# A change to a kernel

A Trainium2 kernel in raw Bass. Each change is traced through the code before it is run; then its result is given, and at the end why.

## The inputs

From the reference program:

~~~python
D_MODEL = 1024
BATCH = 1
SEQ = 256
DEPTH = 2
HEAD_DIM = 64
MIX_WIDTH = D_MODEL
MOBA_HEADS = 6
MLSTM_HEADS = 4
SWA_Q_HEADS = 6
SWA_KV_HEADS = 2
MOBA_WIDTH = MOBA_HEADS * HEAD_DIM
MLSTM_WIDTH = MLSTM_HEADS * HEAD_DIM
SWA_Q_WIDTH = SWA_Q_HEADS * HEAD_DIM
SWA_KV_WIDTH = SWA_KV_HEADS * HEAD_DIM
MOBA_BLOCK = 256
MOBA_TOPK = 3
MOBA_Q_CHUNK = 64
MLSTM_CHUNK = 64
CONV_WIDTH = 4
SWA_WINDOW = 128
ROPE_THETA = 10000.0
D_FF = 4 * D_MODEL
NORM_EPS = 1e-6
IN_SPLITS = (MOBA_WIDTH, MOBA_WIDTH, MOBA_WIDTH, SWA_Q_WIDTH, SWA_KV_WIDTH, SWA_KV_WIDTH, 2 * MLSTM_WIDTH, MLSTM_WIDTH, MLSTM_WIDTH, MLSTM_HEADS, MLSTM_HEADS)
IN_WIDTH = sum(IN_SPLITS)
RET_HEADS = D_MODEL // 128
RET_QK_DIM = 64
RET_V_DIM = 128
RET_QK = RET_HEADS * RET_QK_DIM
RET_V = RET_HEADS * RET_V_DIM
CHUNK = 128
ROPE_BASE = 10000.0
POOL_WINDOWS = (2, 4, 8, 16)
POOL_GROUPS = len(POOL_WINDOWS)
POOL_DIM = D_MODEL // 2
POOL_GROUP_DIM = POOL_DIM // POOL_GROUPS
N_BRANCH = 2
N_MOD = 6
def setup_inputs(seed=0):
    out = dict(first_inputs(seed))
    for name, value in second_inputs(seed + 1).items():
        if name != "x":
            out[name + "_2"] = value
    return out
def setup_inputs(seed=0):
    import zlib
    import numpy as np
    out = dict(_drawn_inputs(seed))
    spreads = {}
    factors = {'conv_b': 4.173,
     'igate_b': 35.783,
     'mlstm_norm': 4.624,
     'moba_q_norm': 8.0,
     'moba_k_norm': 8.0,
     'swa_q_norm': 8.0,
     'swa_k_norm': 8.0,
     'swa_sinks': 3.728,
     'b_ada_2': 8.0,
     'norm1_2': 8.0,
     'pool_scale_2': 6.306,
     'norm2_2': 8.0,
     'final_norm_2': 8.151}
    for name, (base, spread) in spreads.items():
        noise = np.random.default_rng([zlib.crc32(name.encode()), seed]).standard_normal(out[name].shape)
        drawn = base * np.exp(spread * noise) if base else spread * noise
        out[name] = __import__('jax').numpy.asarray(drawn.astype(out[name].dtype))
    for name, factor in factors.items():
        out[name] = (out[name] * factor).astype(out[name].dtype)
    return out
~~~

## The kernel

This version passes the check below. Parts that the changes do not touch are left out, as marked.

~~~python
from contextlib import ExitStack
import concourse.bass as bass
from concourse import mybir
F32 = mybir.dt.float32
F32R = mybir.dt.float32r
ACT = mybir.ActivationFunctionType
ALU = mybir.AluOpType
AX = mybir.AxisListType.X
ds = bass.ds
P = 128
D = 1024
S = 256
KT = D // P
LAYERS = 2
SLOTS = 4
EPS = 1e-6
HD = 64
# ... lines 18 to 20 left out
A_UNITS = A_PROJ + A_OUT + A_UP + A_DOWN // 4
# ... lines 22 to 29 left out
B_UNITS = B_PROJ + B_RET + B_POOL + B_OUT + B_FFN + B_FFO // 4
B_Q, B_K, B_V, B_G, B_PIN, B_ARET, B_APOOL = 0, 4, 8, 16, 24, 28, 36
FFO_PARTS = (6, 6, 5, 5)
FFO_AT = (0, 6, 12, 17)
# ... lines 34 to 43 left out
def shape_constants():
# ... lines 45 to 57 left out
    ang = t.astype(f)[None, :] * inv[p % (HD // 2)][:, None]
# ... lines 59 to 66 left out
    for h in range(4):
        c[h, K_SEL + h * P:K_SEL + (h + 1) * P] = 1.0
        c[h, K_PAIR + h * HD:K_PAIR + (h + 1) * HD] = 1.0
# ... lines 70 to 78 left out
        self.eng, self.sem, self.base, self.n = eng, sem, base, 0
# ... lines 80 to 85 left out
    def link(self, ins):
        self.wait(self.done(ins))
def program(nc, consts, x, ln1, w_in, conv_w, conv_b, igate_b, fgate_b, mlstm_norm, moba_q_norm, moba_k_norm,
# ... lines 89 to 92 left out
    with ctx:
        def sb(name, shape, dt=F32, stack=ctx):
            return stack.enter_context(nc.sbuf_tensor(name, shape, dt))
        def sem(name):
            return ctx.enter_context(nc.semaphore(name))
# ... lines 98 to 104 left out
        y_hi = sb("y_hi", [P, KT, S], F32R)
        y_lo = sb("y_lo", [P, KT, S], F32R)
# ... lines 107 to 115 left out
        lgate = sb("lgate", [4, 2])
        ones4 = sb("ones4", [4, S])
        sinkrow = sb("sinkrow", [1, 12])
        sink = sb("sink", [P, 12])
# ... lines 120 to 125 stand in the diff
        ssq = sb("ssq", [P, S])
        spare = sb("spare", [P, 2])
        wgrp = sb("wgrp", [P, LAYERS * 4, P])
        with ExitStack() as first:
# ... lines 130 to 149 left out
        with ExitStack() as mix_a:
# ... lines 151 to 162 left out
            rv = sb("rv", [P, 2, 512], F32, mix_a)
            rr = sb("rr", [P, 2, 512], F32, mix_a)
            r_tmp = sb("r_tmp", [P, 512], F32, mix_a)
            st_mx = sb("st_mx", [P, 2, 2], F32, mix_a)
            st_nb = sb("st_nb", [P, 2, 2], F32, mix_a)
            st_den = sb("st_den", [P, 2, 2], F32, mix_a)
            st_es = sb("st_es", [P, 2, 2], F32, mix_a)
            st_rec = sb("st_rec", [P, 2, 2], F32, mix_a)
# ... lines 171 to 174 left out
            marg = sb("marg", [P, 2, 384], F32, mix_a)
            mw = sb("mw", [P, 2, 384], F32, mix_a)
        with ExitStack() as mix_b:
            projb = sb("projb", [P, 44, S], F32, mix_b)
            vtokb = sb("vtokb", [P, 4, 4, P], F32, mix_b)
# ... lines 180 to 185 stand in the diff
        blk = con[:, K_BLK:K_BLK + P]
        rotm = con[:, K_ROT:K_ROT + P]
        swpm = con[:, K_SWP:K_SWP + P]
        cos = con[:, K_COS:K_COS + S]
# ... lines 190 to 192 left out
        acc = ctx.enter_context(nc.psum_tensor("acc", [P, SLOTS, 512], F32))
        mx = ctx.enter_context(nc.psum_tensor("mx", [P, 4, 512], F32))
# ... lines 195 to 197 left out
        slab_used = sem("slab_used")
        acc_free = sem("acc_free")
# ... lines 200 to 226 left out
        chain_a = sem("chain_a")
        chain_b = sem("chain_b")
        chain_up = sem("chain_up")
        chain_ffn = sem("chain_ffn")
        chain_ret = sem("chain_ret")
# ... lines 232 to 238 stand in the diff
        f_abs = sem("f_abs"); f_ln = sem("f_ln"); f_M = sem("f_M"); f_G = sem("f_G"); f_E = sem("f_E")
        f_bc = sem("f_bc"); f_bcsb = sem("f_bcsb"); f_uc = sem("f_uc"); f_ucsb = sem("f_ucsb")
        f_exp = sem("f_exp"); ml_v = sem("ml_v"); ml_ln = sem("ml_ln"); ml_rs = sem("ml_rs")
# ... lines 242 to 248 stand in the diff
        b_rot = sem("b_rot"); b_rope = sem("b_rope"); b_vt = sem("b_vt"); b_vsb = sem("b_vsb")
        b_s = sem("b_s"); b_p = sem("b_p"); b_ret = sem("b_ret"); b_sq = sem("b_sq"); b_ss = sem("b_ss")
        b_r = sem("b_r"); b_y = sem("b_y"); b_gx = sem("b_gx"); b_ax = sem("b_ax")
        b_pool = sem("b_pool"); b_grp = sem("b_grp"); b_z = sem("b_z"); b_mrg = sem("b_mrg")
# ... lines 253 to 260 left out
        def _(sp):
# ... lines 262 to 280 left out
            for n, v in enumerate((moba_q_norm, moba_k_norm, swa_q_norm, swa_k_norm)):
                for half in range(2):
                    sp.dma_start(rows[100 + 2 * n:102 + 2 * n, 1, half * HD:(half + 1) * HD], v).then_inc(s_rows, 16)
# ... lines 284 to 341 left out
        def _(pool):
            nc.gpsimd.memset(raw[:, 0:2], 0.0).then_inc(lo_ready, SLOTS)
            nc.gpsimd.memset(ada_acc[:, 0, 2:4], 0.0).then_inc(slab_used, SLOTS)
            nc.gpsimd.memset(ada_acc[:, 0, 6:8], 0.0).then_inc(ada_sum, 2)
            nc.gpsimd.memset(ada_acc[:, 0, 8:10], 0.0).then_inc(g_used, 2)
# ... lines 347 to 359 left out
        def _(act):
            def split(Q, js=(0, 1, 2, 3), kts=(KT,) * 4):
                for j in js:
                    act.wait_ge(landed[j], Q * 16 + 16)
                    act.wait_ge(slab_used, Q * 4 + j + 1)
                    nc.scalar.activation(w_hi[:, j, 0:kts[j]], raw[:, j, 0:kts[j]], ACT.Copy).then_inc(hi_ready, 1)
            def norm_squares(v, x0):
                for kt in range(KT):
# ... lines 368 to 370 left out
                    nc.scalar.activation(tmp4[:, kt % 4], xT[:, kt], ACT.Square).then_inc(n_sq, 1)
                act.wait_ge(n_var, v + 1)
                rsqrt_seed(rstd[:], var[:], n_ln, n_rs, v)
            def norm_scaled(v, x0, ready, gain, early, late):
                def hi(kt):
# ... lines 376 to 378 left out
                    nc.scalar.activation(h_hi[:, kt, 0:S], xT[:, kt], ACT.Copy, scale=gain(kt)).then_inc(n_hi, 1)
                def square(kt):
                    if kt >= 4:
                        act.wait_ge(n_acc, v * KT + kt - 3)
                    nc.scalar.activation(tmp4[:, kt % 4], xT[:, kt], ACT.Square).then_inc(n_sq, 1)
# ... lines 384 to 394 left out
                rsqrt_seed(rstd[:], var[:], n_ln, n_rs, v)
            def rsqrt_seed(r, x, ln_done, done, n):
                nc.scalar.activation(r, x, ACT.Ln).then_inc(ln_done, 1)
                act.wait_ge(ln_done, n + 1)
                nc.scalar.activation(r, r, ACT.Exp, scale=-0.5).then_inc(done, 1)
# ... lines 400 to 408 left out
            with act.Fori(0, LAYERS) as l:
                q0 = l * A_QUADS
                u0 = l * A_UNITS + KT
                def split_one(i):
                    split(q0 + i // 4, (i % 4,))
                def values(b):
                    act.wait_ge(v_t, l * 3 + b + 1)
                    nc.scalar.activation(vtok[:, b].rearrange("p a n -> p (a n)"), mx[:, 3 if b else 2], ACT.Copy).then_inc(v_sb, 1)
                def head_square(g):
                    act.wait_ge(acc_free, u0 + (12, 14, 16, 21, 23)[g])
                    if g == 0:
                        act.wait_ge(ml_ss, l + 1)
                    if g >= 2:
                        act.wait_ge(qk_ss, l * 5 + g - 1)
# ... lines 423 to 432 stand in the diff
                        act.wait_ge(ml_nd, l * 4 + h - 1)
                    nc.scalar.activation(mw[:, h % 2], marg[:, h % 2], ACT.Exp, scale=-1.0).then_inc(ml_w, 1)
                norm_scaled(l * 2, l * A_UNITS, (nxa_ready, l + 1), lambda k: nx_a[:, k:k + 1], lambda: split(q0, (0, 1, 2)),
# ... lines 436 to 439 left out
                nc.scalar.activation(g_e[:], g_a[:], ACT.Exp).then_inc(f_exp, 1)
                act.wait_ge(f_exp, l + 1)
                nc.scalar.activation(g_a[:], g_e[:], ACT.Ln, bias=1.0).then_inc(f_ln, 1)
# ... lines 443 to 445 left out
                nc.scalar.activation(g_E[:], g_G[:], ACT.Exp, scale=-1.0).then_inc(f_E, 1)
                split_one(9)
                for n in range(2):
                    act.wait_ge(f_bc, l * 3 + n + 1)
                    nc.scalar.activation(mbc[:, 2 * n:2 * n + 2].rearrange("p h t -> p (h t)"), mx[:, 1 + n],
                                         ACT.Copy).then_inc(f_bcsb, 1)
                split_one(10)
                act.wait_ge(f_bc, l * 3 + 3)
                nc.scalar.activation(ebc, mx[:, 0], ACT.Copy).then_inc(f_bcsb, 1)
# ... lines 455 to 457 left out
                act.wait_ge(acc_free, u0 + 8)
# ... lines 459 to 472 left out
                nc.scalar.activation(sqq[:, 0], mh, ACT.Square).then_inc(ml_sq, 1)
                split_one(19)
                act.wait_ge(ml_v, l + 1)
                rsqrt_seed(rr[:, 0], rv[:, 0], ml_ln, ml_rs, l)
# ... lines 477 to 497 left out
                nc.scalar.activation(skswap[:], mx[:, 3, 0:S], ACT.Copy).then_inc(swp_sb, 1)
                def exps(h):
                    i = h % 2
                    act.wait_ge(at_nb, l * 12 + h + 1)
# ... lines 502 to 524 stand in the diff
                    for j in range(4):
                        split(q0 + 9 + it, (j,))
                        act.wait_ge(acc_free, u0 + 32 + it * 4 + j + 1)
                        nc.scalar.activation(u_hi[:, ds(it * 4 + j, 1)], tmp4[:, j % 2].unsqueeze(1), ACT.Square).then_inc(u_hi_ready, 1)
                with act.Fori(17, A_QUADS) as q:
                    split(q0 + q)
            with act.Fori(0, LAYERS) as l:
                q0 = l * B_QUADS + LAYERS * A_QUADS
                u0 = l * B_UNITS + LAYERS * A_UNITS + KT
# ... lines 534 to 539 left out
                def values(g):
                    act.wait_ge(b_vt, l * 4 + g + 1)
                    nc.scalar.activation(vtokb[:, g].rearrange("p a n -> p (a n)"), mx[:, 2 + g % 2], ACT.Copy).then_inc(b_vsb, 1)
# ... lines 543 to 551 left out
                for q in range(4):
# ... lines 553 to 555 left out
                    nc.scalar.activation(sqb[:], mx[:, 2], ACT.Square).then_inc(b_sq, 1)
# ... lines 557 to 559 left out
                    rsqrt_seed(rb[:], bv[:], b_ln, b_rs, l * 4 + q)
                    if q == 0:
                        act.wait_ge(acc_free, u0 + 24)
# ... lines 563 to 569 left out
                act.wait_ge(acc_free, u0 + B_PROJ)
# ... lines 571 to 577 left out
                norm_scaled(l * 2 + 5, u0 + 56, (g_ready, l + LAYERS + 1), lambda k: lv[:, 16 + k:17 + k],
                            lambda: split(q0 + 16, (0, 1)), lambda: split(q0 + 16, (2, 3)))
                nc.scalar.preload_act_table(ACT.Silu)
                with act.Fori(0, 11) as it:
                    for i in range(2):
                        act.wait_ge(g_scaled, l * 22 + it * 2 + i + 1)
                        nc.scalar.activation(tmp4[:, i], tmp4[:, i], ACT.Silu, bias=shift_w[:, 2 * i:2 * i + 1]).then_inc(g_exp, 1)
                        split(q0 + 17 + it, (2 * i, 2 * i + 1))
                with act.Fori(28, B_QUADS) as q:
                    split(q0 + q, kts=FFO_PARTS)
# ... lines 588 to 590 left out
        def _(dve):
            V = nc.vector
            def refine(c, r, x, t, wait=True):
                c.link(V.tensor_tensor(t, r, r, ALU.mult))
                c.link(V.scalar_tensor_tensor(t, t, -0.5, x, ALU.mult, ALU.mult))
                m = c.done(V.scalar_tensor_tensor(r, t, 1.5, r, ALU.add, ALU.mult))
                if wait:
                    c.wait(m)
            def norm_rstd(c, v, wait=True):
                for k in range(KT):
                    dve.wait_ge(n_sq, v * KT + k + 1)
                    if k:
                        dve.wait_ge(n_acc, v * KT + k)
                        V.tensor_tensor(ssq[:], ssq[:], tmp4[:, k % 4], ALU.add).then_inc(n_acc, 1)
# ... lines 605 to 607 left out
                V.tensor_scalar(var[:], mx[:, 0, 0:S], D * EPS, None, ALU.add).then_inc(n_var, 1)
                dve.wait_ge(n_rs, v + 1)
                refine(c, rstd[:], var[:], rs_tmp[:], wait)
# ... lines 611 to 621 left out
            def ada_products(l, a, slot, turn):
# ... lines 623 to 626 left out
                for k in range(1, KT):
                    ins = V.scalar_tensor_tensor(ada_acc[:, slot], ada[:, slot, k], cact[:, k:k + 1], ada_acc[:, slot],
                                                 ALU.mult, ALU.add)
# ... lines 630 to 633 left out
            def ada_columns(l, a, slot):
                e = l * ADA + a
                dve.wait_ge(ada_col, e + 1)
                V.tensor_tensor(modT[:, ds(e * 2, 2)], mx[:, 3, 2 * slot:2 * slot + 2],
# ... lines 638 to 643 stand in the diff
                V.tensor_copy(xT[:, 2 * b:2 * b + 2].rearrange("p k t -> p (k t)"), mx[:, b]).then_inc(acc_free, 2)
            dve.wait_ge(boot_t, 5)
            boot.link(V.tensor_copy(vecT[:], acc[:, 0, 0:VECS]))
            boot.link(V.tensor_scalar(vecT[:, 0:V_C], vecT[:, 0:V_C], float(D) ** 0.5, None, ALU.mult))
            boot.link(V.tensor_scalar(vecT[:, V_MLN:VECS], vecT[:, V_MLN:VECS], float(HD) ** 0.5, None, ALU.mult))
            V.tensor_copy(nx_a[:], vecT[:, V_LN1:V_LN1 + KT]).then_inc(nxa_ready, 1)
            dve.wait_ge(boot_t, 6)
            boot.link(V.tensor_copy(sink[:], acc[:, 1, 0:12]))
            dve.wait_ge(boot_a, 1)
            dve.wait_ge(s_small, 48)
            with dve.Fori(0, LAYERS) as l:
# ... lines 655 to 662 left out
                c.done(V.tensor_copy(lsink[:], sink[:, ds(l * 6, 6)]))
# ... lines 664 to 666 left out
                u0 = l * A_UNITS + KT
                def to_sbuf(*slabs):
                    for i in slabs:
                        dve.wait_ge(slab_used, (q0 + i // 4) * 4 + i % 4 + 1 + SLOTS)
                        if i < 2:
                            V.tensor_tensor((gi, gf)[i][:], acc[0:4, i, 0:S], rstd[0:4], ALU.mult).then_inc(acc_free, 1)
                        else:
                            V.tensor_tensor(proj[:, A_ORDER[i]], acc[:, i % 4, 0:S], rstd[:], ALU.mult).then_inc(acc_free, 1)
                def convolve(j):
                    for k in range(4):
                        src = proj[:, C_XQK + k]
                        w = lambda tap: lv[:, 20 + tap * 4 + k:21 + tap * 4 + k]
                        if j == 0:
                            marks[k] = c.done(V.tensor_scalar(cv[:, k], src, w(3), lv[:, 16 + k:17 + k], ALU.mult, ALU.add))
                        else:
                            c.wait(marks[k])
                            ins = V.scalar_tensor_tensor(cv[:, k, j:], src[:, 0:S - j], w(3 - j), cv[:, k, j:],
                                                         ALU.mult, ALU.add)
                            if j < 3 or k < 3:
                                marks[k] = c.done(ins)
                            else:
                                ins.then_inc(cv_ready, 1)
                                dve.wait_ge(cv_ready, l + 1)
                groups = QK_GROUPS
# ... lines 691 to 703 stand in the diff
                                                     ALU.mult, ALU.mult)
                    ins.then_inc(qk_n, 1)
                    dve.wait_ge(qk_n, l * 5 + g + 1)
                def rope(g):
                    pair = proj[:, groups[g]:groups[g] + 2]
                    dve.wait_ge(qk_n, l * 5 + g + 1)
# ... lines 710 to 713 left out
                    V.tensor_tensor(pair, pair, rot[:].rearrange("p (c t) -> p c t", c=2), ALU.add).then_inc(qk_rope, 1)
                    dve.wait_ge(qk_rope, l * 5 + g + 1)
                def arguments(h):
# ... lines 717 to 720 left out
                    V.scalar_tensor_tensor(marg[:, i, 0:S], mbc[:, h], nucol[:, h:h + 1], con[:, K_MT:K_MT + S],
                                           ALU.add, ALU.add)
                    V.scalar_tensor_tensor(marg[:, i, S:384], mbc[:, h, P:S], nucol[:, 4 + h:5 + h], con[:, K_MT:K_MT + P],
                                           ALU.add, ALU.add).then_inc(ml_arg, 1)
                    dve.wait_ge(ml_arg, l * 4 + h + 1)
                def weigh(h):
                    dve.wait_ge(ml_s, l * 4 + h + 1)
                    dve.wait_ge(ml_w, l * 4 + h + 1)
                    V.scalar_tensor_tensor(mw[:, h % 2], mx[:, h % 2, 0:384], HD ** -0.5, mw[:, h % 2],
# ... lines 730 to 732 left out
                to_sbuf(0, 1)
                dve.wait_ge(acc_free, u0 + 2)
                c.done(V.tensor_scalar(gi[:], gi[:], lgate[:, 0:1], None, ALU.add))
                c.link(V.tensor_scalar(gf[:], gf[:], lgate[:, 1:2], None, ALU.add))
                V.scalar_tensor_tensor(g_a[:], gf[:], -1.0, gf[:], ALU.mult, ALU.min).then_inc(f_abs, 1)
                dve.wait_ge(f_abs, l + 1)
                to_sbuf(2)
                dve.wait_ge(f_ln, l + 1)
                c.link(V.scalar_tensor_tensor(gf[:], gf[:], 0.0, g_a[:], ALU.min, ALU.subtract))
                c.link(V.tensor_tensor_scan(g_F[:], ones4[:], gf[:], 0.0, ALU.mult, ALU.add))
# ... lines 743 to 745 left out
                V.tensor_tensor(g_G[:], g_F[:], g_M[:], ALU.add).then_inc(f_G, 1)
                dve.wait_ge(f_G, l + 1)
                to_sbuf(3, 4, 5)
                V.tensor_copy(nx_a[:], vecT[:, ds(l * KT + V_LN1 + KT, KT)]).then_inc(nxa_ready, 1)
                c.done(V.scalar_tensor_tensor(nx[:, 0:KT], modT[:, KT:2 * KT], 1.0, vecT[:, V_N1:V_N1 + KT], ALU.add, ALU.mult))
                V.tensor_copy(nx[:, KT:], modT[:, 0:KT]).then_inc(nx_ready, 1)
                dve.wait_ge(acc_free, u0 + 6)
# ... lines 753 to 755 left out
                to_sbuf(6)
                convolve(2)
                to_sbuf(7)
# ... lines 759 to 764 left out
                to_sbuf(8, 9)
                weigh(0)
                to_sbuf(10)
                arguments(2)
                weigh(1)
                to_sbuf(11)
# ... lines 771 to 773 left out
                to_sbuf(12)
                dve.wait_ge(ml_nd, l * 4 + 4)
                dve.wait_ge(f_bcsb, l * 3 + 3)
                c.link(V.scalar_tensor_tensor(r_tmp[:], mx[:, 3], -1.0, ebc, ALU.mult, ALU.max))
                c.link(V.tensor_tensor(r_tmp[:], mx[:, 3], r_tmp[:], ALU.max))
                to_sbuf(13)
                c.link(V.reciprocal(r_tmp[:], r_tmp[:]))
                to_sbuf(14)
                c.link(V.tensor_tensor(mh, mx[:, 2], r_tmp[:], ALU.mult))
# ... lines 783 to 786 left out
                to_sbuf(15)
                dve.wait_ge(ml_ss, l + 1)
                V.tensor_scalar(rv[:, 0], mx[:, 0], HD * EPS, None, ALU.add).then_inc(ml_v, 1)
                dve.wait_ge(ml_v, l + 1)
                to_sbuf(16)
                dve.wait_ge(ml_rs, l + 1)
                refine(c, rr[:, 0], rv[:, 0], r_tmp[:])
                for k in range(2):
                    c.link(V.scalar_tensor_tensor(mh[:, k * S:(k + 1) * S], mh[:, k * S:(k + 1) * S], lv[:, 36 + k:37 + k],
                                                  rr[:, 0, k * S:(k + 1) * S], ALU.mult, ALU.mult))
                mh2 = mh.rearrange("p (c t) -> p c t", c=2)
# ... lines 798 to 817 stand in the diff
                rope(3)
                rope(4)
                def maxima(h):
# ... lines 821 to 823 left out
                    if h >= 2:
                        dve.wait_ge(at_e, l * 12 + h - 1)
                    V.tensor_tensor(sm[:, i], mx[:, i, 0:384], con[:, mask:mask + 384], ALU.add).then_inc(at_m, 1)
                    dve.wait_ge(at_m, l * 12 + h + 1)
                    c.done(V.tensor_reduce(st_mx[:, i, 0:1], sm[:, i, 0:P], AX, ALU.max))
                    c.link(V.tensor_reduce(st_mx[:, i, 1:2], sm[:, i, P:384], AX, ALU.max))
                    if h >= 6:
                        ins = V.tensor_scalar(st_nb[:, i], st_mx[:, i], -HD ** -0.5, lnegsink[:, h - 6:h - 5], ALU.mult, ALU.min)
                    else:
                        ins = V.tensor_scalar(st_nb[:, i], st_mx[:, i], -HD ** -0.5, None, ALU.mult)
                    ins.then_inc(at_nb, 1)
                    dve.wait_ge(at_nb, l * 12 + h + 1)
# ... lines 836 to 852 stand in the diff
                maxima(1)
                for h in range(12):
                    probabilities(h)
# ... lines 856 to 862 left out
                dve.wait_ge(slab_used, (q0 + 7) * 4 + 4 + SLOTS)
                for k in range(KT):
                    V.tensor_tensor(xT[:, k], acc[:, k // 2, k % 2 * S:(k % 2 + 1) * S], xT[:, k], ALU.add).then_inc(acc_free, 1)
                norm_scaled(l * 2 + 1, lambda k: lv[:, 8 + k:9 + k])
                with dve.Fori(0, 4) as it:
                    for half in range(2):
                        a = it * 2 + half
                        def low(j):
# ... lines 871 to 873 left out
                            V.tensor_tensor(u_lo[:, ds(unit, 1)], tmp4[:, 2 + j % 2:3 + j % 2], u_hi[:, ds(unit, 1)].bitcast(F32),
                                            ALU.subtract).then_inc(u_ready, 1)
                        ada_products(l, a, half, it)
                        for j in range(4):
                            i = j % 2
                            unit = it * 8 + half * 4 + j
                            dve.wait_ge(slab_used, (q0 + 8) * 4 + unit + 1 + SLOTS)
                            if j == 0:
                                dve.wait_ge(chain_n, l * 6 + 6)
                            V.scalar_tensor_tensor(tmp4[:, i], acc[:, j, 0:S], 0.0, rstd[:], ALU.max, ALU.mult).then_inc(acc_free, 1)
                            if j >= 1:
                                low(j - 1)
                            dve.wait_ge(acc_free, u0 + 32 + unit + 1)
# ... lines 887 to 889 left out
                with dve.Fori(0, 2) as it:
                    for n in range(4):
# ... lines 892 to 896 left out
                        dve.wait_ge(slab_used, (q0 + 16 + it * 4 + n) * 4 + 4 + SLOTS)
                        V.tensor_tensor(xT[:, k], acc[:, n, 0:S].unsqueeze(1), xT[:, k], ALU.add).then_inc(acc_free, 1)
# ... lines 899 to 902 left out
            with dve.Fori(0, LAYERS) as l:
                c = Chain(dve, chain_b, l * CHAIN_B)
                q0 = l * B_QUADS + LAYERS * A_QUADS
                u0 = l * B_UNITS + LAYERS * A_UNITS + KT
                dve.wait_ge(acc_free, u0)
# ... lines 908 to 911 left out
                V.scalar_tensor_tensor(lv[:, 16:24], lm[:, 32:40], 1.0, vecT[:, ds(l * 8 + V_N2, 8)], ALU.add, ALU.mult).then_inc(g_ready, 1)
                def unit_out(to, i, j):
                    V.tensor_copy(shift_w[:, j:j + 1], acc[:, j, S:S + 1])
                    V.tensor_tensor(to, acc[:, j, 0:S].unsqueeze(1), rstd[:].unsqueeze(1), ALU.mult).then_inc(chain_ev, 1)
                    dve.wait_ge(chain_ev, l * B_PROJ + i + 1)
                    V.tensor_scalar(to, to, shift_w[:, j:j + 1], None, ALU.add).then_inc(acc_free, 1)
                with dve.Fori(0, 4) as it:
                    for j in range(4):
                        if j == 0:
                            dve.wait_ge(chain_n, l * 8 + 16)
                        dve.wait_ge(slab_used, (q0 + it) * 4 + j + 1 + SLOTS)
                        unit_out(projb[:, ds(it * 4 + j, 1)], it * 4 + j, j)
                def to_sbuf(*chunks):
                    for i in chunks:
                        dve.wait_ge(slab_used, (q0 + i // 4) * 4 + i % 4 + 1 + SLOTS)
                        unit_out(projb[:, i:i + 1], i, i % 4)
                dve.wait_ge(acc_free, u0 + 16)
                def rope2(g):
# ... lines 930 to 934 left out
                    V.tensor_tensor(pair, pair, r3, ALU.add).then_inc(b_rope, 1)
# ... lines 936 to 945 left out
                def mean_squares(q):
                    dve.wait_ge(b_ss, l * 4 + q + 1)
                    V.tensor_scalar(bv[:], mx[:, 3], 1.0 / P, EPS, ALU.mult, ALU.add).then_inc(b_r, 1)
                    dve.wait_ge(b_r, l * 4 + q + 1)
                def gated(q):
                    g2 = projb[:, B_G + 2 * q:B_G + 2 * q + 2].rearrange("p c t -> p (c t)")
                    dve.wait_ge(b_rs, l * 4 + q + 1)
                    refine(c, rb[:], bv[:], b_tmp[:])
                    c.link(V.tensor_tensor(rb[:], mx[:, 2], rb[:], ALU.mult))
                    dve.wait_ge(b_gx, l + 1)
                    c.link(V.tensor_tensor(rb[:], rb[:], g2, ALU.mult))
                    r3 = rb[:].rearrange("p (c t) -> p c t", c=2)
                    c.link(V.tensor_copy(y_hi[:, 2 * q:2 * q + 2], r3))
                    V.tensor_tensor(y_lo[:, 2 * q:2 * q + 2], r3, y_hi[:, 2 * q:2 * q + 2].bitcast(F32),
                                    ALU.subtract).then_inc(b_y, 1)
                    dve.wait_ge(b_y, l * 4 + q + 1)
                def pooled(g):
                    src = projb[:, B_PIN + g]
                    c.link(V.tensor_copy(pad[:, 0, 16:], src))
                    for n in range(g + 1):
                        a, b = n % 2, 1 - n % 2
                        step = 1 << n
                        c.link(V.tensor_tensor(pad[:, b, 16:], pad[:, a, 16:], pad[:, a, 16 - step:16 + S - step], ALU.add))
# ... lines 969 to 977 left out
                to_sbuf(16)
                rope2(2)
                to_sbuf(17)
                rope2(3)
                to_sbuf(18)
                decayed(0)
                decayed(1)
                to_sbuf(19, 20)
                for q in range(4):
                    mean_squares(q)
                    to_sbuf(21 + 4 * q, 22 + 4 * q)
# ... lines 989 to 997 stand in the diff
                        pooled(2 * q - 4)
                        pooled(2 * q - 3)
                to_sbuf(*range(37, 44))
# ... lines 1001 to 1008 left out
                with dve.Fori(0, 2) as it:
                    for j in range(4):
                        k = ds(it * 4 + j + B_ARET, 1)
                        dve.wait_ge(b_ax, l * 2 + 1)
                        dve.wait_ge(slab_used, (q0 + 11 + it) * 4 + j + 1 + SLOTS)
                        V.tensor_tensor(projb[:, k], acc[:, j, 0:S].unsqueeze(1), projb[:, k], ALU.mult).then_inc(acc_free, 1)
                for j in range(4):
# ... lines 1016 to 1019 left out
                    dve.wait_ge(slab_used, (q0 + 13) * 4 + j + 1 + SLOTS)
                    V.tensor_tensor(ap2, acc[:, j].rearrange("p (c t) -> p c t", c=2), ap2, ALU.mult).then_inc(acc_free, 1)
                    dve.wait_ge(acc_free, u0 + B_PROJ + B_RET + j + 1)
                    e.link(V.tensor_tensor(ap2, ap2, ar2, ALU.add))
                    e.link(V.tensor_copy(y_hi[:, 2 * j:2 * j + 2], ap2))
                    V.tensor_tensor(y_lo[:, 2 * j:2 * j + 2], ap2, y_hi[:, 2 * j:2 * j + 2].bitcast(F32),
                                    ALU.subtract).then_inc(b_mrg, 1)
                    dve.wait_ge(b_mrg, l * 4 + j + 1)
                for j in range(8):
                    dve.wait_ge(slab_used, (q0 + 14) * 4 + j + 1 + SLOTS)
                    V.scalar_tensor_tensor(xT[:, j], acc[:, j % 4, 0:S], lm[:, 16 + j:17 + j], xT[:, j], ALU.mult,
                                           ALU.add).then_inc(acc_free, 1)
                dve.wait_ge(g_ready, l + LAYERS + 1)
                norm_scaled(l * 2 + 5, lambda k: lv[:, 16 + k:17 + k], lm[:, 24:32])
                with dve.Fori(0, 11) as it:
                    for i in range(2):
# ... lines 1036 to 1041 left out
                        dve.wait_ge(slab_used, (q0 + 16 + it) * 4 + 2 * i + 1 + SLOTS)
                        V.tensor_copy(shift_w[:, 2 * i:2 * i + 1], acc[:, 2 * i, S:S + 1])
                        V.tensor_tensor(gate, acc[:, 2 * i, 0:S], rstd[:], ALU.mult).then_inc(g_scaled, 1)
                        dve.wait_ge(slab_used, (q0 + 16 + it) * 4 + 2 * i + 2 + SLOTS)
                        V.tensor_copy(shift_w[:, 2 * i + 1:2 * i + 2], acc[:, 2 * i + 1, S:S + 1])
                        e.link(V.tensor_tensor(up, acc[:, 2 * i + 1, 0:S], rstd[:], ALU.mult))
                        dve.wait_ge(g_exp, l * 22 + unit + 1)
                        V.scalar_tensor_tensor(up, up, shift_w[:, 2 * i + 1:2 * i + 2], gate, ALU.add, ALU.mult).then_inc(acc_free, 2)
                        dve.wait_ge(acc_free, u0 + 64 + unit * 2 + 2)
                        e.link(V.tensor_copy(u_hi[:, to], tmp4[:, 2 + i:3 + i]))
                        V.tensor_tensor(u_lo[:, to], tmp4[:, 2 + i:3 + i], u_hi[:, to].bitcast(F32),
                                        ALU.subtract).then_inc(g_used, 1)
                c = Chain(dve, chain_nx, l)
                c.done(V.scalar_tensor_tensor(nx[:, 0:KT], modT[:, ds(l * MOD + MOD + KT, KT)], 1.0,
                                              vecT[:, ds(l * KT + V_N1 + KT, KT)], ALU.add, ALU.mult))
                V.tensor_copy(nx[:, KT:], modT[:, ds(l * MOD + MOD, KT)]).then_inc(nx_ready, 1)
                for n in range(8):
                    dve.wait_ge(slab_used, (q0 + 27 + n) * 4 + 4 + SLOTS)
                    V.scalar_tensor_tensor(xT[:, n], acc[:, n % 4, 0:S], lm[:, 40 + n:41 + n], xT[:, n], ALU.mult,
                                           ALU.add).then_inc(acc_free, 1)
# ... lines 1062 to 1065 left out
            for b in range(4):
                dve.wait_ge(fin_t, b + 1)
                V.tensor_copy(raw[:, b // 2, b % 2 * 4:(b % 2 + 1) * 4].rearrange("p k n -> p (k n)"), acc[:, b]).then_inc(fin_sb, 1)
        @block.tensor
        def _(pe):
# ... lines 1071 to 1073 left out
            def slab(Q, j, rhs_hi, rhs_lo, outp, first=True, last=True, kts=KT, lhs=None, before=None):
                pe.wait_ge(lo_ready, Q * 4 + j + 1 + SLOTS)
                for k in range(kts):
                    if before:
                        before(k)
                    wh, wl = (w_hi[:, j, k], w_lo[:, j, k]) if lhs is None else lhs(k)
                    mm(outp, wh, rhs_hi(k), start=first and k == 0, stop=False)
                    mm(outp, wh, rhs_lo(k), start=False, stop=False)
                    ins = mm(outp, wl, rhs_hi(k), start=False, stop=last and k == kts - 1)
                return ins
# ... lines 1084 to 1086 left out
            def dense(q, n, rhs, unit0, ready, width=S):
                with pe.Fori(0, n) as it:
                    pe.wait_ge(*ready)
                    for j in range(4):
                        pe.wait_ge(acc_free, unit0 + it * 4 + j + 1)
                        slab(q + it, j, lambda k: rhs[0][:, k], lambda k: rhs[1][:, k], acc[:, j, 0:width]).then_inc(slab_used, 1)
# ... lines 1093 to 1109 left out
            nc.tensor.transpose(acc[:, 0, P:VECS], rows[0:VECS - P, 1], con[0:VECS - P, K_ID:K_ID + VECS - P]).then_inc(boot_t, 1)
            pe.wait_ge(s_small, 48)
            mm(acc[:, 1, 0:12], one[0:1, :], sinkrow[:], start=True, stop=True).then_inc(boot_t, 1)
            pe.wait_ge(boot_v, 4)
            with pe.Fori(0, LAYERS) as l:
                q0 = l * A_QUADS
                u0 = l * A_UNITS + KT - SLOTS
                def project(*slabs):
                    for i in slabs:
                        pe.wait_ge(acc_free, u0 + i + 1)
                        slab(q0 + i // 4, i % 4, h_hi_of, h_lo_of, acc[:, i % 4, 0:S],
                             before=(lambda k: pe.wait_ge(h_ready, l * 16 + k + 1)) if i == 0 else None).then_inc(slab_used, 1)
                def values(b):
                    pe.wait_ge(acc_free, u0 + SLOTS + (10, 18, 24)[b])
                    if b == 0:
                        pe.wait_ge(f_bcsb, l * 3 + 2)
                    if b == 1:
                        pe.wait_ge(ml_y, l + 1)
# ... lines 1128 to 1135 left out
                def sums(g):
                    pe.wait_ge(qk_sq, l * 5 + g + 1)
                    if g >= 1:
                        pe.wait_ge(qk_r, l * 5 + g)
                    else:
                        pe.wait_ge(ml_v, l + 1)
                    mm(mx[:, 0], blk, sqq[:, g % 2], start=True, stop=True).then_inc(qk_ss, 1)
                def partners(g):
                    pe.wait_ge(qk_n, l * 5 + g + 1)
# ... lines 1145 to 1230 left out
                def out_slab(w, half):
                    k = W_ORDER[w]
                    pe.wait_ge(lo_ready, (q0 + 6) * 4 + w + 1 + SLOTS)
                    if w == 0:
                        pe.wait_ge(ml_y, l + 1)
                        pe.wait_ge(acc_free, u0 + A_PROJ + SLOTS)
                    if w >= 2:
                        pe.wait_ge(at_y, l * 12 + 2 * (w - 1))
                    for n in range(4 * half, 4 * half + 4):
                        o = acc[:, n // 2, n % 2 * S:(n % 2 + 1) * S]
                        mm(o, w_hi[:, w % 4, n], y_hi[:, k], start=w == 0 and n % 2 == 0, stop=False)
                        mm(o, w_hi[:, w % 4, n], y_lo[:, k], start=False, stop=False)
                        ins = mm(o, w_lo[:, w % 4, n], y_hi[:, k], start=False, stop=w == KT - 1 and n % 2 == 1)
                    if half:
                        ins.then_inc(slab_used, 1)
                def at_scores(h):
                    i, b = h % 2, h % 2 * HD
# ... lines 1248 to 1251 left out
                    if h < 6:
                        q, key = proj[b:b + HD, C_MQ + h // 2], proj[b:b + HD, C_MK + h // 2]
                    else:
                        g = h - 6
                        q = proj[b:b + HD, C_SQ + g // 2]
                        key = proj[b:b + HD, C_SK] if g // 3 * HD == b else skswap[b:b + HD]
# ... lines 1258 to 1262 left out
                for h in range(12):
                    i, b = h % 2, h % 2 * HD
# ... lines 1265 to 1267 left out
                    if h >= 1:
                        pe.wait_ge(at_pt, l * 12 + h)
                    else:
                        pe.wait_ge(swp_sb, l + 1)
                    for n, a in enumerate((0, P, 2 * P)):
                        ins = nc.tensor.transpose(mx[:, 2, a:a + P], pr[:, i, a:a + P], ident)
                    ins.then_inc(at_t, 1)
                    out_slab((h + 1) // 2, (h + 1) % 2)
                    pe.wait_ge(at_pt, l * 12 + h + 1)
                    if h >= 2:
                        pe.wait_ge(at_y, l * 12 + h - 1)
                    if h < 6:
                        v = lambda t: vtok[:, 1 + h // 4, 2 * (h // 2 % 2) + t, b:b + HD]
                    else:
                        v = lambda t: vtok[:, 2, 2 + t, (h - 6) // 3 * HD:(h - 6) // 3 * HD + HD]
                    mm(mx[b:b + HD, 3, 0:S], v(0), pT[:, i, 0:S], start=True, stop=False)
                    mm(mx[b:b + HD, 3, P:S], v(1), pT[:, i, S:384], start=False, stop=True).then_inc(at_o, 1)
# ... lines 1285 to 1287 left out
                def up(it, half, first=False):
                    for j in range(4):
                        pe.wait_ge(acc_free, u0 + 32 + it * 8 + half * 4 + j + 1)
                        slab(q0 + 8 + it * 2 + half, j, h_hi_of, h_lo_of, acc[:, j, 0:S],
                             before=(lambda k: pe.wait_ge(h_ready, l * 16 + KT + k + 1)) if first and j == 0 else None).then_inc(slab_used, 1)
                        if first and j == 1:
                            norm_sum(l * 2 + 1)
                    ada_partitions(l, it * 2 + half, half)
                up(0, 0, True)
                up(0, 1)
                with pe.Fori(1, 4) as it:
# ... lines 1299 to 1308 stand in the diff
                                ada_partitions(l, it * 8 + 8 + 2 * n + j // 2, j // 2)
            with pe.Fori(0, LAYERS) as l:
                q0 = l * B_QUADS + LAYERS * A_QUADS
                u0 = l * B_UNITS + LAYERS * A_UNITS + KT - SLOTS
                def project(*chunks):
                    for i in chunks:
                        pe.wait_ge(acc_free, u0 + i + 1)
                        slab(q0 + i // 4, i % 4, lambda k: h_hi[:, k], lambda k: h_lo[:, k], acc[:, i % 4, 0:S + 2],
                             before=(lambda k: pe.wait_ge(h_ready, l * 16 + 32 + k + 1)) if i == 0 else None).then_inc(slab_used, 1)
# ... lines 1318 to 1320 left out
                dense(q0 + 1, 3, (h_hi, h_lo), u0 + 4, (h_ready, l * 16 + 32 + KT), S + 2)
# ... lines 1322 to 1334 left out
                def ret_scores(h):
                    k, b = h // 2, h % 2 * HD
                    if h >= 2:
                        pe.wait_ge(b_p, l * 8 + h - 1)
                    for a, t, n in ((0, 0, S), (S, P, P)):
                        ins = mm(mx[:, h % 2, a:a + n], projb[b:b + HD, B_K + k, t:t + P], projb[b:b + HD, B_Q + k, t:t + n],
# ... lines 1341 to 1355 left out
                pe.wait_ge(acc_free, u0 + SLOTS + 8)
# ... lines 1357 to 1359 left out
                pe.wait_ge(acc_free, u0 + SLOTS + 16)
# ... lines 1361 to 1391 left out
                dense(q0 + 11, 2, (y_hi, y_lo), u0 + 44, (b_y, l * 4 + 4))
                pe.wait_ge(b_z, l * 4 + 4)
                for j in range(4):
                    pe.wait_ge(acc_free, u0 + 52 + j + 1)
                    flat = [w[:, j].rearrange("p k n -> p (k n)") for w in (w_hi, w_lo)]
                    for n in range(2):
# ... lines 1398 to 1404 stand in the diff
                         before=(lambda k: pe.wait_ge(h_ready, l * 16 + 32 + KT + k + 1)) if j == 0 else None).then_inc(slab_used, 1)
                    if j == 1:
# ... lines 1407 to 1416 stand in the diff
            pe.wait_ge(acc_free, LAYERS * (A_UNITS + B_UNITS) + KT)
            pe.wait_ge(fin_h, KT)
            for b in range(4):
                for n in range(4):
                    kt, t = 4 * (b % 2) + n, b // 2
                    ins = nc.tensor.transpose(acc[:, b, n * P:(n + 1) * P], hf[:, kt, t * P:(t + 1) * P], ident)
# ... lines 1423 to 1440 left out
~~~

## The check

Each version is built for the chip and then run in the instruction-level simulator with its race detector on. The run must end, and the outputs must be finite and agree with the reference within bounds. A version can fail by a data race, a semaphore race, a deadlock, NaN or inf, wrong values, a read of memory that it has not written, or a refusal by the build. The simulator fills memory that was never written with NaN and refuses most reads of bytes that still belong to an earlier tile.

## Change 1, to the kernel above

~~~diff
--- before.py
+++ after.py
@@ -120,6 +120,7 @@
         lsink = sb("lsink", [P, 6])
         lnegsink = sb("lnegsink", [P, 6])
         cact = sb("cact", [P, KT])
+        head_eps = sb("head_eps", [P, 1])
         rstd = sb("rstd", [P, S])
         var = sb("var", [P, S])
         rs_tmp = sb("rs_tmp", [P, S])
@@ -180,6 +181,7 @@
         sm, pr = marg, mw
         pT = sqq[:, :, 0:384]
         rot = r_tmp
+        seed2 = [t[:].rearrange("p a b -> p (a b)")[:, 0:512] for t in (marg, mw)]
         ebc, mh = rv[:, 1], rr[:, 1]
         one = con[:, K_ONE:K_ONE + P]
         ident = con[:, K_ID:K_ID + P]
@@ -232,7 +234,7 @@
         chain_pool = sem("chain_pool")
         chain_ada = sem("chain_ada")
         v_t = sem("v_t"); v_sb = sem("v_sb")
-        qk_sq = sem("qk_sq"); qk_ss = sem("qk_ss"); qk_r = sem("qk_r"); qk_ln = sem("qk_ln"); qk_s = sem("qk_s"); qk_n = sem("qk_n")
+        qk_sq = sem("qk_sq"); qk_ss = sem("qk_ss"); qk_r = sem("qk_r"); qk_ln = sem("qk_ln"); qk_s = sem("qk_s"); qk_e = sem("qk_e"); qk_n = sem("qk_n")
         qk_rot = sem("qk_rot"); qk_rope = sem("qk_rope")
         swp_t = sem("swp_t"); swp_sb = sem("swp_sb")
         cv_ready = sem("cv_ready"); cv_silu = sem("cv_silu")
@@ -242,7 +244,7 @@
         ml_s = sem("ml_s"); ml_arg = sem("ml_arg"); ml_w = sem("ml_w"); ml_p = sem("ml_p"); ml_nd = sem("ml_nd")
         ml_xo = sem("ml_xo"); ml_h = sem("ml_h"); ml_sq = sem("ml_sq"); ml_ss = sem("ml_ss"); ml_y = sem("ml_y")
         at_s = sem("at_s"); at_m = sem("at_m"); at_nb = sem("at_nb"); at_e = sem("at_e"); at_p = sem("at_p")
-        at_t = sem("at_t"); at_pt = sem("at_pt"); at_o = sem("at_o"); at_y = sem("at_y")
+        at_t = sem("at_t"); at_pt = sem("at_pt"); at_o = sem("at_o"); at_y = sem("at_y"); at_hi = sem("at_hi")
         b_ln = sem("b_ln"); b_rs = sem("b_rs")
         g_used = sem("g_used")
         u_ready = sem("u_ready")
@@ -423,10 +425,14 @@
                     nc.scalar.activation(sqq[:, g % 2], proj[:, QK_GROUPS[g]:QK_GROUPS[g] + 2].rearrange("p c t -> p (c t)"),
                                          ACT.Square).then_inc(qk_sq, 1)
                 def head_seed(g):
-                    act.wait_ge(qk_r, l * 5 + g + 1)
+                    act.wait_ge(qk_ss, l * 5 + g + 1)
                     if g >= 2:
                         act.wait_ge(qk_n, l * 5 + g - 1)
-                    rsqrt_seed(rr[:, g % 2], rv[:, g % 2], qk_ln, qk_s, l * 5 + g)
+                    nc.scalar.activation(rv[:, g % 2], mx[:, 0], ACT.Identity, bias=head_eps[:]).then_inc(qk_r, 1)
+                    act.wait_ge(qk_r, l * 5 + g + 1)
+                    rsqrt_seed(rr[:, g % 2], rv[:, g % 2], qk_ln, qk_e, l * 5 + g)
+                    act.wait_ge(qk_e, l * 5 + g + 1)
+                    nc.scalar.activation(seed2[g % 2], rr[:, g % 2], ACT.Square).then_inc(qk_s, 1)
                 def weights(h):
                     act.wait_ge(ml_arg, l * 4 + h + 1)
                     if h >= 2:
@@ -502,23 +508,29 @@
                     if h >= 2:
                         act.wait_ge(at_t, l * 12 + h - 1)
                     for t, (a, b) in enumerate(((0, P), (P, 3 * P))):
-                        nc.scalar.activation(pr[:, i, a:b], sm[:, i, a:b], ACT.Exp, bias=st_nb[:, i, t:t + 1],
+                        ins = nc.scalar.activation(pr[:, i, a:b], sm[:, i, a:b], ACT.Exp, bias=st_nb[:, i, t:t + 1],
                                              scale=HD ** -0.5, accum_out=st_den[:, i, t:t + 1])
                     if h >= 6:
-                        nc.scalar.activation(st_es[:, i], st_nb[:, i], ACT.Exp,
-                                             bias=lsink[:, h - 6:h - 5]).then_inc(at_e, 1)
-                    else:
-                        nc.scalar.activation(st_es[:, i], lsink[:, 0:2], ACT.Copy, scale=0.0).then_inc(at_e, 1)
+                        ins = nc.scalar.activation(st_es[:, i], st_nb[:, i], ACT.Exp, bias=lsink[:, h - 6:h - 5])
+                    ins.then_inc(at_e, 1)
                 exps(0)
+                def output_hi(h):
+                    k = h // 2 if h < 6 else 5 + (h - 6) // 2
+                    b = h % 2 * HD
+                    act.wait_ge(at_o, l * 12 + h + 1)
+                    nc.scalar.activation(y_hi[b:b + HD, k], mx[b:b + HD, 3, 0:S], ACT.Copy).then_inc(at_hi, 1)
                 for h in range(12):
                     if h + 1 < 12:
                         exps(h + 1)
+                    if h >= 1:
+                        output_hi(h - 1)
                     act.wait_ge(at_t, l * 12 + h + 1)
                     if h >= 2:
                         act.wait_ge(at_o, l * 12 + h - 1)
                     nc.scalar.activation(pT[:, h % 2], mx[:, 2, 0:384], ACT.Copy).then_inc(at_pt, 1)
                     if h in (2, 3, 5, 7, 9, 11):
                         split_one((28, 29, 30, 31, 32, 33)[(2, 3, 5, 7, 9, 11).index(h)])
+                output_hi(11)
                 norm_scaled(l * 2 + 1, u0 + A_PROJ, (g_ready, l + 1), lambda k: lv[:, 8 + k:9 + k], lambda: split_one(34),
                             lambda: split_one(35))
                 with act.Fori(0, 8) as it:
@@ -638,6 +650,7 @@
                                 vecT[:, ds(e * 2 + V_BADA, 2)], ALU.add).then_inc(ada_out, 1)
             boot = Chain(dve, boot_v, 0)
             V.memset(ones4[:], 1.0)
+            V.memset(head_eps[:], HD * EPS)
             V.memset(modT[:], 0.0)
             for b in range(4):
                 dve.wait_ge(boot_t, b + 1)
@@ -691,13 +704,11 @@
                 def gain_of(chunk):
                     n = 0 if chunk < C_MK else 1 if chunk < C_MV else 2 if chunk < C_SK else 3
                     return lv[:, 38 + n:39 + n]
-                def head_squares(g):
-                    dve.wait_ge(qk_ss, l * 5 + g + 1)
-                    V.tensor_scalar(rv[:, g % 2], mx[:, 0], HD * EPS, None, ALU.add).then_inc(qk_r, 1)
-                    dve.wait_ge(qk_r, l * 5 + g + 1)
                 def head_norm(g):
                     dve.wait_ge(qk_s, l * 5 + g + 1)
-                    refine(c, rr[:, g % 2], rv[:, g % 2], r_tmp[:])
+                    r, r2 = rr[:, g % 2], seed2[g % 2]
+                    c.link(V.scalar_tensor_tensor(r2, r2, -0.5, rv[:, g % 2], ALU.mult, ALU.mult))
+                    c.link(V.scalar_tensor_tensor(r, r2, 1.5, r, ALU.add, ALU.mult))
                     for i in range(2):
                         ch = groups[g] + i
                         ins = V.scalar_tensor_tensor(proj[:, ch], proj[:, ch], gain_of(ch), rr[:, g % 2, i * S:(i + 1) * S],
@@ -798,20 +809,15 @@
                 c.link(V.tensor_copy(y_hi[:, 3:5], mh2))
                 V.tensor_tensor(y_lo[:, 3:5], mh2, y_hi[:, 3:5].bitcast(F32), ALU.subtract).then_inc(ml_y, 1)
                 dve.wait_ge(ml_y, l + 1)
-                head_squares(0)
                 to_sbuf(17)
-                head_squares(1)
                 head_norm(0)
                 to_sbuf(18, 19)
-                head_squares(2)
                 head_norm(1)
                 rope(0)
                 to_sbuf(20, 21)
-                head_squares(3)
                 head_norm(2)
                 rope(1)
                 to_sbuf(22, 23)
-                head_squares(4)
                 head_norm(3)
                 rope(2)
                 head_norm(4)
@@ -836,17 +842,17 @@
                 def probabilities(h):
                     i = h % 2
                     dve.wait_ge(at_e, l * 12 + h + 1)
-                    c.link(V.tensor_tensor(st_rec[:, i], st_den[:, i], st_es[:, i], ALU.add))
-                    c.link(V.reciprocal(st_rec[:, i], st_rec[:, i]))
+                    if h >= 6:
+                        c.link(V.tensor_tensor(st_den[:, i], st_den[:, i], st_es[:, i], ALU.add))
+                    c.link(V.reciprocal(st_rec[:, i], st_den[:, i]))
                     V.tensor_scalar(pr[:, i, 0:P], pr[:, i, 0:P], st_rec[:, i, 0:1], None, ALU.mult)
                     V.tensor_scalar(pr[:, i, P:384], pr[:, i, P:384], st_rec[:, i, 1:2], None, ALU.mult).then_inc(at_p, 1)
                     dve.wait_ge(at_p, l * 12 + h + 1)
                 def outputs(h):
                     k = h // 2 if h < 6 else 5 + (h - 6) // 2
                     b = h % 2 * HD
-                    dve.wait_ge(at_o, l * 12 + h + 1)
+                    dve.wait_ge(at_hi, l * 12 + h + 1)
                     o = mx[b:b + HD, 3, 0:S]
-                    c.link(V.tensor_copy(y_hi[b:b + HD, k], o))
                     V.tensor_tensor(y_lo[b:b + HD, k], o, y_hi[b:b + HD, k].bitcast(F32), ALU.subtract).then_inc(at_y, 1)
                     dve.wait_ge(at_y, l * 12 + h + 1)
                 maxima(0)
@@ -989,9 +995,13 @@
                     if q + 1 < 4:
                         decayed(2 * q + 2)
                         decayed(2 * q + 3)
-                    to_sbuf(23 + 4 * q)
-                    gated(q)
-                    to_sbuf(24 + 4 * q)
+                    if q == 0:
+                        to_sbuf(23)
+                        gated(q)
+                        to_sbuf(24)
+                    else:
+                        gated(q)
+                        to_sbuf(23 + 4 * q, 24 + 4 * q)
                     if q >= 2:
                         if q == 2:
                             dve.wait_ge(acc_free, u0 + B_PIN + 4)
@@ -1299,10 +1309,10 @@
                     up(it, 0)
                     up(it, 1)
                 with pe.Fori(0, 2) as it:
-                    pe.wait_ge(u_ready, l * 32 + 32)
                     for n in range(4):
                         pe.wait_ge(acc_free, u0 + 64 + it * 4 + n + 1)
                         for j in range(4):
+                            pe.wait_ge(u_ready, l * 32 + (j + 1) * KT)
                             slab(q0 + 16 + it * 4 + n, j, lambda k: u_hi[:, j * KT + k], lambda k: u_lo[:, j * KT + k],
                                  acc[:, n, 0:S], j == 0, j == 3).then_inc(slab_used, 1)
                             if j % 2:
@@ -1398,7 +1408,10 @@
                         ins = slab(q0 + 13, j, h_hi_of, h_lo_of, acc[:, j, n * S:(n + 1) * S], kts=4,
                                    lhs=lambda k: [f[:, k * 256 + n * P:k * 256 + (n + 1) * P] for f in flat])
                     ins.then_inc(slab_used, 1)
-                dense(q0 + 14, 2, (y_hi, y_lo), u0 + 56, (b_mrg, l * 4 + 4))
+                for j in range(8):
+                    pe.wait_ge(acc_free, u0 + 56 + j + 1)
+                    slab(q0 + 14 + j // 4, j % 4, lambda k: y_hi[:, k], lambda k: y_lo[:, k], acc[:, j % 4, 0:S],
+                         before=(lambda k: pe.wait_ge(b_mrg, l * 4 + k // 2 + 1)) if j == 0 else None).then_inc(slab_used, 1)
                 for j in range(4):
                     pe.wait_ge(acc_free, u0 + 64 + j + 1)
                     slab(q0 + 16, j, lambda k: h_hi[:, k], lambda k: h_lo[:, k], acc[:, j, 0:S + 2],
@@ -1407,10 +1420,10 @@
                         norm_sum(l * 2 + 5)
                 dense(q0 + 17, 10, (h_hi, h_lo), u0 + 68, (h_ready, l * 16 + 32 + 2 * KT), S + 2)
                 with pe.Fori(0, 2) as it:
-                    pe.wait_ge(g_used, l * 22 + 22 + 2)
                     for n in range(4):
                         pe.wait_ge(acc_free, u0 + 108 + it * 4 + n + 1)
                         for j in range(4):
+                            pe.wait_ge(g_used, l * 22 + FFO_AT[j] + FFO_PARTS[j] + 2)
                             slab(q0 + 27 + it * 4 + n, j, lambda k: u_hi[:, FFO_AT[j] + k], lambda k: u_lo[:, FFO_AT[j] + k],
                                  acc[:, n, 0:S], j == 0, j == 3, kts=FFO_PARTS[j]).then_inc(slab_used, 1)
             norm_sum(8)
~~~

### Trace

1. Hunks in diff order.
 - New `head_eps` [P,1] in SBUF.
 - `seed2`: flat 512-column views of `marg` and `mw`.
 - New semaphores `qk_e` and `at_hi`.
 - `head_seed` on ScalarE now waits for `qk_ss`, writes `rv[:, g % 2]` from `mx[:, 0]`, increments `qk_r`, then runs Ln, Exp and a Square into `seed2`.
 - `exps` drops the zero `st_es` for h < 6. `output_hi` on ScalarE writes `y_hi` from `mx[..., 3]`.
 - VectorE memsets `head_eps`, loses `head_squares`, and gets a shorter `head_norm`.
 - `probabilities` adds into `st_den`; `outputs` waits for `at_hi`.
 - The B mixer moves `to_sbuf(23 + 4 * q)` behind `gated(q)` for q ≥ 1.
 - PE waits on `u_ready`, `b_mrg` and `g_used` become finer.

2. `head_eps`: the only write is `V.memset(head_eps[:], HD * EPS)` at boot, ahead of linked VectorE work. ScalarE reads it after `qk_ss`. PE reaches that only after `boot_v` 4 and the layer work, so the memset comes first. A [P,1] fp32 bias pointer is legal for an ACTIVATE, and ScalarE may read `mx` in PSUM. Closed.

3. `seed2` against old contents: each of `marg` and `mw` holds 2*384 = 768 columns, and 512 are used. The last PE reader of `mw` is the mLSTM product. `head_square(0)` waits for `ml_ss` at l+1, which PE issues after those products and after VectorE formed `mh` from them. For g ≥ 2 `act.wait_ge(qk_n, l * 5 + g - 1)` covers reuse: g=2 needs l*5+1, set by `head_norm(0)`; g=4 needs l*5+3, set by `head_norm(2)`. `maxima(0)` writes `sm` after `head_norm(4)` on the same queue, behind `qk_n` waits. `exps(0)` writes `pr` after `at_nb`. Closed.

4. Arithmetic of `head_norm`: r2 = r², then r2*(-0.5)*x, then (r2+1.5)*r. This is the old `refine` with its square moved. `qk_s` now follows the Square, and `qk_e` lies between. Values hold.

5. `mx[:, 0]` reuse: `sums(g)` waits for `qk_r` at l*5+g, now posted by the Identity that reads the bank. g=1 needs the read of g=0; g=4 needs four reads. For `sums(0)` the wait is `ml_v`, which follows VectorE's read of `mx[:, 0]`. The bank is safe.

6. Is `rv[:, 0]` free when `head_seed(0)` writes it? VectorE uses it in the mLSTM norm: `V.tensor_scalar(rv[:, 0], mx[:, 0], HD * EPS, ...)` with `ml_v`, then `to_sbuf(16)`, then `dve.wait_ge(ml_rs, l + 1)`, then `refine(c, rr[:, 0], rv[:, 0], r_tmp[:])`. After that come two products reading `rr[:, 0]`, the `y_hi`/`y_lo` writes, and `ml_y`. Previously `head_squares(0)` stood after `dve.wait_ge(ml_y, l + 1)`, and ScalarE waited for its `qk_r`. So every ScalarE write to `rr` came after `ml_y`, and the write to `rv` was in VectorE's own order.

7. The new chain at l=0: `head_square(0)` waits for `acc_free` at u0+12 and `ml_ss` 1, then posts `qk_sq` 1. `sums(0)` waits for `qk_sq` 1 and `ml_v` 1, then posts `qk_ss` 1. `head_seed(0)` waits for `qk_ss` 1, has no `qk_n` wait, and writes `rv[:, 0]`. None of these increments follows `refine`. `ml_v` precedes it. ScalarE's own `ml_rs` starts it but says nothing of its end.

8. Could PE order save it? `values(1)` waits for `ml_y` and for `acc_free` at slab 17. In the passing code `to_sbuf(17)` stood behind `head_squares(0)`, which waited for `qk_ss` 1. A `sums(0)` behind `values(1)` would therefore have deadlocked. So `sums(0)` is ahead of `values(1)` on PE, and the `ml_y` wait there does not cover it. PE slab 21 likewise needs slab 17 evacuated and falls later.

9. Could ScalarE's own earlier waits save it? Its call order between the mLSTM seed and the attention part is left out. A `values(1)` or a split of slab 25 placed before `head_seed(0)` would imply `ml_y`. No printed line puts one there, and `head_seed` itself names none. Splits up to slab 21 need only slab 17 used, hence slab 13 evacuated, which is before `refine`.

10. The same test for g=1: `rr[:, 1]` is `mh`. `head_seed(1)` waits for `qk_ss` 2. `sums(1)` waits for `qk_sq` 2 and `qk_r` 1, both now ScalarE's. `head_square(1)` needs only `acc_free` u0+14. The Ln into `rr[:, 1]` can therefore meet VectorE's scaling of `mh` and its copy to `y_hi`. The same missing edge is involved.

11. Attention: `output_hi(h)` reads `mx[b:b+64, 3]` after `at_o`, and `outputs(h)` reads it after `at_hi`. PE rewrites that half at h+2 behind `at_y` of h. The neighbouring head uses the other two quadrants, which the Trainium skill's PSUM page (bank collisions) measures as clean. ScalarE at h=3 runs `exps(4)`, then `output_hi(2)`, which needs PE's product 2. Its `at_pt` 3 was posted one trip earlier. The split of slab 29 at h=3 needs w=1 used, done at PE h=2. The last head is handled by `output_hi(11)`. VectorE's call order in this loop is left out.

12. `exps` and `probabilities`: for h < 6 `at_e` rides on the second Exp, and `st_es` is not read. `exps(h+2)` overwrites `st_den` after `at_t`, itself after `at_p`. Closed.

13. Fine PE waits: `u_ready` thresholds are 8, 16, 24, 32 for u chunks 0..31 written in unit order. `g_used` needs 8, 14, 19, 24, i.e. 6, 12, 17, 22 plus the initial 2. `b_mrg` for k=0..7 gives 1,1,2,2,3,3,4,4, so j ≥ 1 finds 4 reached. `acc_free` still guards each bank. Closed.

14. B mixer: `gated(0)` still follows `to_sbuf(23)`, needed by ScalarE's `acc_free` u0+24. For q=1 slabs 25 and 26 are out before `gated(1)`, which reads gates 18 and 19. Whether a split behind `b_rs` needs slab 27 lies in left-out lines, so no fault is shown.

15. Weighing: the one printed edge lost without replacement is `ml_y` before ScalarE's writes into `rv[:, 0]`, `rr[:, 0]` and `rr[:, 1]`. Engines run independently, so the Identity and VectorE's `refine` are unordered, and the race detector should report that before any value is compared. The reservation is the left-out ScalarE call order. The forecast is a data race in the head-norm seed of the first A layer.

Verdict before the run: it fails with a data race (chance of passing: 29 in 100).

### Result

The version failed with a data race.

~~~text
RaceCondition: Single-core race (core 0)
WRITE(rv) without proper synchronization with prior op READ(rv) which is DVE instruction #109, but this WRITE is only synchronized with DVE instructions through #106.
Prior Instruction I-3192 : DVE TensorScalarPtr wait:S[chain_a]>=R[DVE_tmp_3189] out=[dt.float32@r_tmp_set:[[512, 128], [1, 512]]] in=[dt.float32@r_tmp_set:[[512, 128], [1, 512]], -0.5, dt.float32@rv_set:[[1024, 128], [1, 512]]] op0=AluOpType.mult reverse0=False op1=AluOpType.mult reverse1=False apply_transpose=False is_tensor_scalar_addr=False is_scalar_tensor_tensor=True is_tensor_tensor_scan=False negate_second_output=False  update:S[chain_a]++1
Current Instruction I-1582 : ACT Activation wait:S[qk_ss]>=R[Activation_tmp_1579] out=[dt.float32@rv_set:[[1024, 128], [1, 512]]] in=[dt.float32@mx_set:[[2048, 128], [1, 512]], dt.float32@head_eps_set:[[1, 128], [1, 1]], 1, 0] func=ActivationFunctionType.Identity  update:S[qk_r]++1
~~~

## Trying a fix

Steps 6, 7 and 15 found this. ACT I-1582 is the Identity into `rv[:, 0]`, waiting on `qk_ss`; DVE #109, I-3192, is the second product of `refine`. The counts reach DVE #106 only, matching `ml_v`. `head_seed` has to wait for `ml_y`.

~~~diff
--- before.py
+++ after.py
@@ -426,4 +426,6 @@
                                          ACT.Square).then_inc(qk_sq, 1)
                 def head_seed(g):
+                    if g == 0:
+                        act.wait_ge(ml_y, l + 1)
                     act.wait_ge(qk_ss, l * 5 + g + 1)
                     if g >= 2:
~~~

`ml_y` follows the mLSTM `refine`, the scaling of `mh` and its copies, so the wait at g=0 also covers `rv[:, 1]` and `rr[:, 1]` at g=1. The old seed reached the same point through `qk_r`, so no new cycle arises there. What remains is a fault this one hid: the left-out call order around `outputs` in attention, and around `gated` against the splits, could still deadlock. That risk is moderate. Chance of passing: 81 in 100.

The patched version passed the check.

The pass confirms that `ml_y` supplies the missing order, and with it that no second fault shows in the check; the patched version was not run on a chip. The wait cures the fault. For the Identity alone the end of `refine` would do, so its overlap with the scaling of `mh` is given up, but the later writes to `rr` need the end of that work. The forecast's deadlock risk rested on left-out call orders.

## Why change 1 failed

The rule, from the overview page of the Trainium skill, is that engines run in parallel and are ordered only through semaphores. Before the change `head_squares(0)` wrote `rv` on VectorE after `dve.wait_ge(ml_y, l + 1)`, and ScalarE waited for its `qk_r`; that one wait also protected `rr`. A chip would be exposed to the same overwrite; whether the timing hits it is not run.

The trace in hindsight. The forecast was right. Steps 6 and 7 decided it: the lost `ml_y` edge, and `ml_v` preceding `refine`. In step 6 "every ScalarE write to `rr` came after `ml_y`" holds only for the head seeds: the mLSTM seed `rsqrt_seed(rr[:, 0], rv[:, 0], ml_ln, ml_rs, l)` writes `rr[:, 0]` before `ml_y`. Step 9 left open whether an earlier ScalarE call supplied the order; the run shows that none did. The race of step 10 on `rr[:, 1]` was not reported; whether the failing version has it rests on the left-out ScalarE call order, and the g = 0 wait rules it out in the patched version. Steps 11 and 14 left call orders open; the patched version keeps those lines and passes, which closes them for the check only.

To carry over. When the first write to a reused buffer moves to another engine, list what ordered the old write: the waits before it, including those that cover the earlier work on its own queue. Then check that the new engine's waits imply the end of the buffer's earlier reads and writes, and do the same for each later write that relied on the old one's signal.
